# A change to a kernel

A Trainium2 kernel in raw Bass. Each change is traced through the code before it is run; then its result is given, and at the end why.

## The inputs

From the reference program:

~~~python
D_MODEL = 1024
BATCH = 1
SEQ = 256
DEPTH = 2
POOL_WINDOWS = (2, 4, 8, 16)
POOL_WIDTH = 512
POOL_GROUP = POOL_WIDTH // len(POOL_WINDOWS)
N_HEADS = 8
HEAD_DIM = 64
ATTN_WIDTH = N_HEADS * HEAD_DIM
MOBA_BLOCK = 256
MOBA_TOP_K = 3
Q_CHUNK = 64
ROPE_THETA = 10000.0
N_BRANCH = 2
IN_WIDTH = POOL_WIDTH + 3 * ATTN_WIDTH + N_BRANCH * D_MODEL
D_FF = 2816
EPS = 1e-6
NEG = -1e30
GDN_HEADS = 4
GDN_DK = 128
GDN_DV = 128
GDN_CONV = 4
GDN_CHUNK = 64
RET_HEADS = 4
RET_DK = 64
RET_DV = 128
RET_CHUNK = 64
DIL_HEADS = 4
DIL_DH = 128
DIL_PATTERNS = ((128, 1), (512, 4), (2048, 16))
DIFF_HEADS = 4
DIFF_DK = 64
DIFF_DV = 128
Q_BLOCK = 128
GDN_QK_W = GDN_HEADS * GDN_DK
GDN_V_W = GDN_HEADS * GDN_DV
GDN_CONV_W = 2 * GDN_QK_W + GDN_V_W
RET_QK_W = RET_HEADS * RET_DK
RET_V_W = RET_HEADS * RET_DV
IN0_SPLITS = (GDN_CONV_W, GDN_V_W, GDN_HEADS, GDN_HEADS, RET_QK_W, RET_QK_W, RET_V_W, RET_V_W)
IN0_W = sum(IN0_SPLITS)
MIX0_W = GDN_V_W + RET_V_W
def setup_inputs(seed=0):
    out = dict(first_inputs(seed))
    for name, value in second_inputs(seed + 1).items():
        if name != "x":
            out[name + "_2"] = value
    return out
def setup_inputs(seed=0):
    import zlib
    import numpy as np
    out = dict(_drawn_inputs(seed))
    spreads = {}
    factors = {'q_norm': 3.072,
     'k_norm': 2.902,
     'l0_ffn1_norm_2': 6.898,
     'l0_mix_norm_2': 3.474,
     'l0_gdn_norm_2': 8.0,
     'l0_ffn2_norm_2': 8.0,
     'l1_ffn1_norm_2': 8.0,
     'l1_mix_norm_2': 15.443,
     'l1_lambda_q1_2': 3.592,
     'l1_lambda_k1_2': 7.087,
     'l1_lambda_k2_2': 8.0,
     'l1_diff_norm_2': 200.0,
     'l1_ffn2_norm_2': 31.612,
     'final_norm_2': 24.286}
    for name, (base, spread) in spreads.items():
        noise = np.random.default_rng([zlib.crc32(name.encode()), seed]).standard_normal(out[name].shape)
        drawn = base * np.exp(spread * noise) if base else spread * noise
        out[name] = jnp.asarray(drawn.astype(out[name].dtype))
    for name, factor in factors.items():
        out[name] = (out[name] * factor).astype(out[name].dtype)
    return out
~~~

## The kernel

This version passes the check below. Parts that the changes do not touch are left out, as marked.

~~~python
from contextlib import ExitStack
import math
from concourse import mybir
F32 = mybir.dt.float32
F32R = mybir.dt.float32r
ALU = mybir.AluOpType
ACT = mybir.ActivationFunctionType
AX_X = mybir.AxisListType.X
P = 128
SEQ = 256
TT = SEQ // P
D = 1024
KT = D // P
DFF = 2816
# ... lines 15 to 17 left out
CH = 256
# ... lines 19 to 29 left out
NORMED = {"ffn": 0, "pool_attn": 0, "delta_ret": 0, "dil_diff": 0}
N_PARAMS = {"ffn": 0, "pool_attn": 8, "delta_ret": 14, "dil_diff": 6}
ROPES = {"ffn": 0, "pool_attn": 2, "delta_ret": 1, "dil_diff": 3}
QK_TURNS = {"ffn": 0, "pool_attn": 2, "delta_ret": 0, "dil_diff": 4}
O_TURNS = {"ffn": 0, "pool_attn": 0, "delta_ret": 4, "dil_diff": 4}
BT_SPLITS = {"ffn": 0, "pool_attn": 3, "delta_ret": 4, "dil_diff": 4}
TURNS = {"ffn": 1, "pool_attn": 2, "delta_ret": 1, "dil_diff": 1}
PRODUCTS = {"ffn": 1, "pool_attn": 3, "delta_ret": 1, "dil_diff": 1}
# ... lines 38 to 44 stand in the diff
TOKEN_PIECES = ((0, 3), (8, 9), (10, 11), (12, 13))
PIECES = {"ffn": 3 * NCH, "pool_attn": 24, "delta_ret": 18, "dil_diff": 16}
def build(nc, program, t):
# ... lines 48 to 54 left out
    round0 = starts(program, ROUNDS)
# ... lines 56 to 60 left out
    with ExitStack() as ctx:
        def sb(name, shape, dt=F32):
            return ctx.enter_context(nc.sbuf_tensor(name, shape, dt))
        def sem(name):
            return ctx.enter_context(nc.semaphore(name))
        bank = [ctx.enter_context(nc.psum_tensor(f"bank{i}", [P, 512], F32)) for i in range(8)]
# ... lines 67 to 70 left out
        xn = sb("xn", [P, TT, D])
        ident_gain = sb("ident_gain", [P, P + (len(program) + 1) * KT])
        ident, gain = ident_gain[:, 0:P], ident_gain[:, P:]
# ... lines 74 to 84 left out
        expsum = sb("expsum", [P, 2, TT, 8])
        negmax = sb("negmax", [P, 2, TT])
        hstat = sb("hstat", [P, 3, 16])
# ... lines 88 to 129 left out
        dve_step = sem("dve_step")
# ... lines 131 to 149 left out
        exp_done = sem("exp_done")
# ... lines 151 to 153 left out
        pt_done = sem("probs_transposed")
        pt_ready = sem("probs_transpose_ready")
        pv_done = sem("pv_done")
        o_ready = sem("attention_round_ready")
# ... lines 158 to 166 left out
            "rqk_turned", "rqk_ready", "rs_done", "rs_ready", "ro_done", "ro_ready", "half_normed", "vw_done", "vn_ready",
            "ds_done", "s_ready", "o_done", "gz_ready", "corner_zero")}
        ba_parts = sb("ba_parts", [P, KT, 16], F32R)
# ... lines 170 to 175 stand in the diff
        block = ctx.enter_context(nc.Block())
        norms = len(program) + 1
        normed0 = starts(program, NORMED)
# ... lines 179 to 181 left out
        def steps_of(p, first, shift):
            return [2 * (p - first) + tt + shift for tt in range(TT) if p >= first - 1 and 2 * (p - first) + tt + shift >= 0]
# ... lines 184 to 204 left out
        def retention_probs(h):
            buf = G["pr"] if h < 2 else G["decay_oa"]
            return buf[:, (h % 2) * 384:(h % 2) * 384 + 384]
        def psum3(b, k):
            return bank[b][:, :].rearrange("p (k q) -> p k q", k=k)
        A = carve(dict(probs=768, probs_t=768, u=1024, q=1024, k=1024, v=1024, sq=1024, rot=1024, qt=1024,
# ... lines 211 to 217 stand in the diff
                       rg=1024, decay_oa=1024, rt=1024, pr=768, mixed=512, inv_t=1024, prod1=512, inv_c=512,
                       ones=128, before=128, after=128, below=128, level=448, sides=448, ret=1024, rope=256,
                       gdn_norm=128, conv=48, alog_dt=8, ba=64, gates=64, e4=16, gc=8, scal=24))
# ... lines 221 to 227 left out
        upper_half, lower_half = slice(0, 64), slice(64, P)
        rstd_diag = G["rt"][:, 0:SEQ]
        rstd_row = gate[:, 0, :]
        at_m = mats(xn[:, 0, :])
        qk_m = mats(xn[:, 1, :])
        state = gate[:, :, :].rearrange("p t c -> p (t c)").rearrange("p (h e) -> p h e", h=4)
# ... lines 234 to 239 stand in the diff
                    (q_t[off:off + width, P:SEQ], k_t[off:off + width, 0:SEQ])]
        @block.sync
        def _(sp):
            def load_x(j):
                tt, cols = j // 2, slice((j % 2) * 512, (j % 2 + 1) * 512)
                sp.dma_start(x[:, tt, cols], t["x"][tt * P:(tt + 1) * P, cols]).then_inc(x_in[j], 16)
# ... lines 246 to 263 left out
            for i, j in enumerate((0, 1, 3)):
                tt, cols = j // 2, slice((j % 2) * 512, (j % 2 + 1) * 512)
                sp.wait_ge(final_ready[j], 1)
                sp.dma_start(t["out"][tt * P:(tt + 1) * P, cols], xn[:, tt, cols]).then_inc(stored, 16)
            sp.wait_ge(stored, 16 * 4)
        @block.gpsimd
        def _(pool):
# ... lines 271 to 278 left out
            def head_rstd(i, n, at=0):
                pool.wait_ge(hmean_ready, i + 1)
                nc.gpsimd.tensor_tensor(hstat[:, 2, at:at + n], hstat[:, 1, at:at + n], minus_half[:, 0:n], ALU.pow).then_inc(hrstd_ready, 1)
            def load_pool_attn(i):
                for name in A_PARAMS:
                    src = t["a_" + name][i] if name in ("pool_w", "pool_scale", "qk_norm") else t["a_" + name]
                    pool.dma_start(A[name], src.to_broadcast([P, 128]) if name == "qk_norm" else src).then_inc(params_in, 16)
                for tt in range(TT):
                    pool.dma_start(tok(A["gates"])[:, tt, :], t["a_b_gate"][i].to_broadcast([P, 2048])).then_inc(params_in, 16)
            def rotate_cq(k):
# ... lines 289 to 297 left out
                nc.gpsimd.tensor_tensor(q, q, rot, ALU.add).then_inc(cq_ready, 1)
            def norm_map(g, i, n):
                pool.wait_ge(exp_done, g + 1)
                pr = A["probs"][:, (g % 2) * 384:(g % 2) * 384 + 384]
                nc.gpsimd.tensor_tensor(expsum[:, 1, :, i], expsum[:, 0, :, i], A["minus_one"], ALU.pow).then_inc(sum_inverted, 1)
# ... lines 303 to 306 left out
            def load_dil_diff():
                for name in B_PARAMS:
                    src = t["b_" + name]
                    pool.dma_start(B[name], src.to_broadcast([P, src.shape[1]]) if src.shape[0] == 1 else src).then_inc(params_in, 16)
# ... lines 311 to 318 left out
            def delta_ret(k):
# ... lines 320 to 365 left out
        def _(act):
# ... lines 367 to 385 left out
            def squares(k):
                for tt in range(TT):
# ... lines 388 to 392 left out
                    nc.scalar.activation(xn[:, tt, :], x[:, tt, :], ACT.Square,
                                         accum_out=stat[:, 0, tt:tt + 1]).then_inc(ss_done, 1)
            def xt_high(turn, norm=None, halves=range(4)):
                for j in halves:
# ... lines 397 to 401 left out
                    if norm is None:
                        nc.scalar.activation(xt_hi[:, 4 * g:4 * g + 4, toks], psum3(4 + j, 4), ACT.Copy).then_inc(xt_hi_done, 1)
                        continue
                    for q in range(4):
# ... lines 406 to 409 left out
                        ins = nc.scalar.activation(xt_hi[:, 4 * g + q, toks], psum3(b, 4)[:, q, :], ACT.Copy,
                                                   scale=gain[:, c:c + 1])
# ... lines 412 to 414 left out
            def ffn(f, k):
                base = first_piece[k]
                def gates(c):
                    for tt in range(TT):
# ... lines 419 to 422 left out
                        nc.scalar.activation(gate[:, tt, :], up_bank(c, tt)[:, 0:CH], ACT.Silu, scale=stat[:, 2, tt:tt + 1]).then_inc(gate_ready, 1)
                def ht_high(c):
# ... lines 425 to 429 left out
                    nc.scalar.activation(hidden_parts(c)[0], hid_t.rearrange("p (k q) -> p k q", k=2),
                                         ACT.Copy).then_inc(ht_hi_done, 1)
# ... lines 432 to 437 left out
                def ahead(j, c):
# ... lines 439 to 445 left out
                    nc.scalar.activation(w_hi[s][:, :], w_raw[s][:, :], ACT.Copy).then_inc(hi_done, 1)
# ... lines 447 to 480 left out
            def take(k, j, dst, func=ACT.Copy, skipped=0):
                if j == 0:
                    act.wait_ge(rstd_ready, TT * (k + 1))
                for tt in range(TT):
# ... lines 485 to 493 stand in the diff
                ins.then_inc(exp_done, 1)
            def take_probs(g):
                act.wait_ge(pt_done, g + 1)
                if g >= 2:
                    act.wait_ge(pv_done, g - 1)
                nc.scalar.activation(A["probs_t"][:, (g % 2) * 384:(g % 2) * 384 + 384], bank[6][:, 0:384], ACT.Copy).then_inc(pt_ready, 1)
            def pair_high(src, dst):
                nc.scalar.activation(dst[0], psum3(src, 2), ACT.Copy).then_inc(bt_hi_done, 1)
            def bt_high(src, scale=None):
                for b in range(2):
                    for r in range(2):
                        ins = nc.scalar.activation(bt_hi[:, 2 * b + r, :], psum3(src + b, 2)[:, r, :], ACT.Copy,
                                                   scale=1.0 if scale is None else scale[:, 2 * b + r:2 * b + r + 1])
                ins.then_inc(bt_hi_done, 1)
            def pool_attn(k, i):
                n0, e0, g0 = first_piece[k], evac0[k], map0[k]
                u, q, kk, v = (tok(A[name]) for name in ("u", "q", "k", "v"))
                for p in range(PIECES["pool_attn"]):
# ... lines 512 to 514 left out
                    if p == 3:
                        take(k, 1, q)
                        act.wait_ge(act_evac, e0 + 4)
                        nc.scalar.activation(A["sq"], A["q"], ACT.Square).then_inc(hsq_done, 1)
# ... lines 519 to 522 left out
                    if p == 5:
# ... lines 524 to 526 left out
                        nc.scalar.activation(A["sq"], A["k"], ACT.Square).then_inc(hsq_done, 1)
# ... lines 528 to 544 left out
                    if p == 12:
                        act.wait_ge(pv_done, g0 + 4)
# ... lines 547 to 556 left out
            def delta_ret(k):
# ... lines 558 to 560 left out
                def take_channels(i):
# ... lines 562 to 566 left out
                    for c in range(4):
                        ins = nc.scalar.activation(co[i % 2][:, c, :], ct[i % 2][:, c, 3:259], ACT.Copy,
                                                   scale=G["conv"][:, (4 * i + c) * 4 + 3:(4 * i + c) * 4 + 4])
# ... lines 570 to 579 left out
                def take_tokens(i, b0, dst, func):
                    for tt in range(TT):
# ... lines 582 to 585 left out
                        nc.scalar.activation(dst[:, tt, :], bank[b0 + tt][:, :], func, scale=stat[:, 2, tt:tt + 1]).then_inc(act_evac, 1)
                def square_output(tt):
                    act.wait_ge(M["o_done"], tt + 1)
                    for h in range(4):
                        ins = nc.scalar.activation(head(G["rv"], 4 * tt + h), psum3(6 + tt, 4)[:, h, :], ACT.Square,
                                                   accum_out=hstat[:, 0, 4 * tt + h:4 * tt + h + 1])
                    ins.then_inc(hsq_done, 1)
                act.wait_ge(params_in, params_at(k))
                nc.scalar.activation(ba_parts[:, :, 0:8], G["ba"].rearrange("p (k c) -> p k c", k=KT), ACT.Copy).then_inc(M["ba_hi"], 1)
                act.wait_ge(rstd_ready, TT * (k + 1))
                for p in range(PIECES["delta_ret"]):
# ... lines 597 to 603 left out
                    if p == 1:
# ... lines 605 to 607 left out
                        nc.scalar.activation(gates[:, 48:56], gates[:, 40:48], ACT.Exp, scale=-1.0).then_inc(M["exps_ready"], 1)
# ... lines 609 to 621 left out
                    if p == 6:
# ... lines 623 to 629 left out
                        nc.scalar.activation(kc, co[0][:, :, P:SEQ], ACT.Copy, scale=-1.0).then_inc(M["kc_ready"], 1)
# ... lines 631 to 646 left out
                    if p == 12:
# ... lines 648 to 650 left out
                        nc.scalar.activation(G["rv"], G["rqk_ob"], ACT.Square).then_inc(hsq_done, 1)
                        act.wait_ge(M["u_done"], 1)
                        nc.scalar.activation(tok(G["u"])[:, 0, :], bank[4][:, :], ACT.Copy).then_inc(M["u_ready"], 1)
                        act.wait_ge(M["ds_done"], 1)
                        nc.scalar.activation(state.rearrange("p h e -> p (h e)"), bank[5][:, :], ACT.Copy).then_inc(M["s_ready"], 1)
                    if p == 13:
                        for pair, half in enumerate((first_half, second_half)):
                            act.wait_ge(ot_done, o_turn0[k] + 1 + pair)
                            pair_high(2 + pair, half)
                        act.wait_ge(M["v_done"], 1)
                        nc.scalar.activation(v_new.rearrange("p h e -> p (h e)"), bank[5][:, :], ACT.Copy).then_inc(M["vn_ready"], 1)
# ... lines 662 to 664 left out
                    if p == 15:
                        for pair, half in enumerate((beside, first_half)):
                            act.wait_ge(ot_done, o_turn0[k] + 3 + pair)
                            pair_high(4 + pair, half)
# ... lines 669 to 680 stand in the diff
                        turned_qk(c0 + 3, "ckt", 4, B)
                        act.wait_ge(ot_done, o_turn0[k] + 1)
                        pair_high(6, first_half)
                    if p == 12:
                        take_probs(g0 + 8)
                    if p == 13:
                        take_probs(g0 + 10)
                    ahead(n0 + p)
# ... lines 689 to 704 stand in the diff
                        turned_qk(c0, "qa", 4, B)
                    if p == 4:
                        turned_qk(c0 + 1, "dkt", 6, B)
                    if p == 11:
                        act.wait_ge(ot_done, o_turn0[k] + 2)
                        pair_high(7, second_half)
                        exp_map(g0 + 8, 0)
                        exp_map(g0 + 9, 1)
# ... lines 713 to 730 left out
            for k, kind in enumerate(program):
                if k == 0:
                    act.dma_start(ident_gain[:, 0:P + KT], t["ident_gain"]).then_inc(id_in, 16)
                    act.wait_ge(half_ready, 1)
                    nc.scalar.activation(hstat[:, 0, :], minus_half[:, :], ACT.Copy).then_inc(table_loaded, 1)
# ... lines 736 to 760 left out
            def square_half(j):
                act.wait_ge(x_ready, 4 * (norms - 2) + j + 1)
                nc.scalar.activation(mix[:, 4096 + j * 512:4608 + j * 512], x[:, j // 2, (j % 2) * 512:(j % 2 + 1) * 512], ACT.Square,
                                     accum_out=hstat[:, 0, j:j + 1]).then_inc(ss_done, 1)
            def scale_half(j):
                tt, cols = j // 2, slice((j % 2) * 512, (j % 2 + 1) * 512)
                act.wait_ge(final_gained, j + 1)
                act.wait_ge(rstd_ready, TT * (norms - 1) + tt + 1)
                nc.scalar.activation(xn[:, tt, cols], xn[:, tt, cols], ACT.Copy, scale=stat[:, 2, tt:tt + 1]).then_inc(final_ready[j], 1)
# ... lines 770 to 774 left out
            act.dma_start(t["out"][P:2 * P, 0:512], xn[:, 1, 0:512]).then_inc(stored, 16)
        @block.vector
        def _(dve):
            steps = [0]
            def link(ins):
                steps[0] += 1
                ins.then_inc(dve_step, 1)
                dve.wait_ge(dve_step, steps[0])
# ... lines 783 to 834 left out
            def ffn(f, k):
# ... lines 836 to 922 left out
            def finish(k, o):
# ... lines 924 to 928 left out
                def gain_half(j):
                    tt, cols = j // 2, slice((j % 2) * 512, (j % 2 + 1) * 512)
# ... lines 931 to 938 left out
                def scale_half(j):
                    tt, cols = j // 2, slice((j % 2) * 512, (j % 2 + 1) * 512)
# ... lines 941 to 959 left out
            def delta_ret(k):
# ... lines 961 to 1029 left out
                def decay_scores(h):
                    dve.wait_ge(M["rs_done"], h + 1)
                    pr = retention_probs(h)
# ... lines 1033 to 1042 left out
                def output_mean(tt):
                    dve.wait_ge(hsq_done, h0 + 3 + tt)
                    cols = slice(4 * tt, 4 * tt + 4)
# ... lines 1046 to 1064 left out
                for p in range(PIECES["delta_ret"]):
# ... lines 1066 to 1127 left out
                    if p == 4:
                        dve.wait_ge(act_evac, e0 + 2)
                        rope(heads(G["rqk_ob"]), heads(G["rg"]), tab[:, 0], tab[:, 1], 64).then_inc(qk_ready, 1)
# ... lines 1131 to 1184 left out
                add_to_x(k, out0[k], 1.0, n0 + last + 2, 2)
            def dil_diff(k):
                n0, e0, g0, rp = first_piece[k], evac0[k], map0[k], rope0[k]
# ... lines 1188 to 1211 stand in the diff
                    link(nc.vector.tensor_tensor(prods, pairs[:, :, 0], pairs[:, :, 1], ALU.mult))
                    nc.vector.tensor_reduce(lam[:, 0:2], prods, AX_X, ALU.add).then_inc(lam_sums, 1)
                    link(nc.vector.tensor_scalar(B["diff_norm"], B["diff_norm"], 1.0 - LAMBDA_INIT, None, ALU.mult))
                def lambda_factor():
                    dve.wait_ge(lam_exp, 1)
                    link(nc.vector.tensor_tensor(lam[:, 4:5], lam[:, 3:4], lam[:, 2:3], ALU.subtract))
                    link(nc.vector.tensor_scalar(lam[:, 5:6], lam[:, 4:5], -LAMBDA_INIT, None, ALU.add))
                def head_mean_square(h):
                    dve.wait_ge(hsq_done, head_norm0[k] + h + 1)
                    nc.vector.tensor_scalar(hstat[:, 1, 2 * h:2 * h + 2], hstat[:, 0, 2 * h:2 * h + 2], 1.0 / P, EPS,
# ... lines 1222 to 1229 stand in the diff
                last = PIECES["dil_diff"] - 1
                for p in range(last + 1):
                    if p == 13:
                        take_round(g0 + 9, 0, 2, x4[:, :, 0])
# ... lines 1234 to 1240 stand in the diff
                        dve.wait_ge(params_in, params_at(k))
                        lambda_sums()
                        rotate("dq", 0, tab, 64)
                    if p == 2:
                        lambda_factor()
                    if p == 3:
                        dve.wait_ge(qk_ready, rp + 1)
# ... lines 1248 to 1266 stand in the diff
                        soft(g0 + 8, DIL_SCALE, B["mask_dil"])
                        soft(g0 + 9, DIL_SCALE, B["mask_dil"])
                        pair_low(bt0[k] + 1, 7, second_half)
                        ahead(n0 + p)
                    if p == 12:
                        soft(g0 + 10, DIL_SCALE, B["mask_dil"])
                        soft(g0 + 11, DIL_SCALE, B["mask_dil"])
# ... lines 1274 to 1290 left out
            def head_mean(c, sq, n, w, scale, eps):
                dve.wait_ge(hsq_done, c + 1)
                link(nc.vector.tensor_reduce(hstat[:, 0, 0:n], sq.rearrange("p (n w) -> p n w", w=w), AX_X, ALU.add))
                nc.vector.tensor_scalar(hstat[:, 1, 0:n], hstat[:, 0, 0:n], scale, eps, ALU.mult, ALU.add).then_inc(hmean_ready, 1)
            def head_scale(c, n, w, x3):
                dve.wait_ge(hrstd_ready, c + 1)
                link(nc.vector.tensor_tensor(x3, x3, hstat[:, 2, 0:n].unsqueeze(2).broadcast_to([P, n, w]), ALU.mult))
            def rope(x, rot, cos, sin, w):
                h, n = w // 2, x.shape[2]
                b = lambda v: v.unsqueeze(2).broadcast_to([P, TT, n, v.shape[2]])
                nc.vector.tensor_tensor(rot[:, :, :, 0:h], x[:, :, :, h:w], b(sin[:, :, 0:h]), ALU.mult)
# ... lines 1302 to 1312 stand in the diff
                nc.vector.tensor_reduce(negmax[:, g % 2, 0:1], pr[:, 0:P], AX_X, ALU.max, negate=True)
                nc.vector.tensor_reduce(negmax[:, g % 2, 1:2], pr[:, P:3 * P], AX_X, ALU.max, negate=True).then_inc(max_ready, 1)
            def take_round(last_map, i0, n, out):
                dve.wait_ge(pv_done, last_map + 1)
                link(nc.vector.reciprocal(expsum[:, 1, :, i0:i0 + n], expsum[:, 0, :, i0:i0 + n]))
                w = 512 // (TT * n)
                nc.vector.tensor_tensor(out, bank[7][:, :].rearrange("p (t n w) -> p t n w", t=TT, n=n),
                                        expsum[:, 1, :, i0:i0 + n].unsqueeze(3).broadcast_to([P, TT, n, w]),
                                        ALU.mult).then_inc(o_ready, 1)
# ... lines 1322 to 1335 left out
            def pool_attn(k, i):
# ... lines 1337 to 1341 left out
                def rotate(which, name):
                    head_scale(c0 + which, 16, 64, A[name].rearrange("p (n w) -> p n w", w=64))
                    rope(heads(A[name]), heads(A["rot"]), rg[:, which, 0], rg[:, which, 1], 64).then_inc(qk_ready, 1)
                last = PIECES["pool_attn"] - 1
                for p in range(last + 1):
# ... lines 1347 to 1369 left out
                    if p in (9, 11, 13, 15):
                        j = (p - 1) // 2
                        for tt in range(TT):
# ... lines 1373 to 1377 left out
                            nc.vector.scalar_tensor_tensor(out=gs, in0=bank[2 * (j % 2) + tt][:, :], scalar=stat[:, 2, tt:tt + 1],
                                                           in1=gs, op0=ALU.mult, op1=ALU.add).then_inc(gate_added, 1)
                    if p == 17:
                        dve.wait_ge(gates_ready, 2 * i + 1)
                        for j in range(4):
                            tt, cols = j // 2, slice((j % 2) * 512, (j % 2 + 1) * 512)
                            half_done(o0, j, n0 + 17)
                            nc.vector.tensor_tensor(xn[:, tt, cols], bank[j][:, :], gates[:, tt, cols], ALU.mult).then_inc(branch_ready, 1)
                            if j == 1:
                                ahead(n0 + p)
                    if p == 19:
                        dve.wait_ge(gates_ready, 2 * i + 2)
                        for j in range(4):
                            tt, cols = j // 2, slice((j % 2) * 512, (j % 2 + 1) * 512)
# ... lines 1392 to 1431 left out
        def _(pe):
# ... lines 1433 to 1470 left out
            def ffn(f, k, n0):
# ... lines 1472 to 1625 left out
            def turn_probs(g):
                if g >= 1:
                    pe.wait_ge(pt_ready, g)
                for c in range(3):
                    ins = nc.tensor.transpose(bank[6][:, c * P:(c + 1) * P],
                                              A["probs"][:, (g % 2) * 384 + c * P:(g % 2) * 384 + (c + 1) * P], ident[:, :])
                ins.then_inc(pt_done, 1)
            def values(g, j, n, vs, rounds_before):
                pe.wait_ge(pt_ready, g + 1)
                if j == 0 and rounds_before:
                    pe.wait_ge(o_ready, rounds_before)
                w = 512 // (TT * n)
                pt = A["probs_t"][:, (g % 2) * 384:(g % 2) * 384 + 384]
                nc.tensor.matmul(bank[7][:, j * w:(j + 1) * w], pt[:, 0:P], vs[0], start=True, stop=True)
                out = bank[7][:, 256 + j * w:256 + (j + 1) * w]
                nc.tensor.matmul(out, pt[:, P:2 * P], vs[0], start=True, stop=False)
                nc.tensor.matmul(out, pt[:, 2 * P:3 * P], vs[1], start=False, stop=True).then_inc(pv_done, 1)
            def values_of_pair(g, bank_half, v0, v1):
                pe.wait_ge(pt_ready, g + 2)
                for tt, (k0, lo) in enumerate(((0, 0), (SEQ, P))):
                    for odd in range(2):
                        out = bank[7][64 * odd:64 * odd + 64, bank_half * SEQ + lo:(bank_half + 1) * SEQ]
                        turned = A["probs_t"][:, odd * 384 + k0:odd * 384 + k0 + SEQ - lo]
# ... lines 1649 to 1652 left out
            def pool_attn(k, i):
# ... lines 1654 to 1735 left out
            def delta_ret(k):
# ... lines 1737 to 1740 left out
                sq = G["u"].rearrange("p (c q) -> p c q", c=4)
# ... lines 1742 to 1822 left out
                def retention_outputs():
                    for h in range(4):
                        pr, cols = retention_probs(h), slice(h * P, (h + 1) * P)
# ... lines 1826 to 1853 left out
                def channels_piece(i, half):
# ... lines 1855 to 1859 left out
                    for c in range(4):
                        out = psum3(b0 + c // 2, 2)[:, c % 2, :]
                        for q in range(4):
                            kt_ = 4 * half + q
                            cols = slice(q * 512 + c * P, q * 512 + (c + 1) * P)
# ... lines 1865 to 2010 left out
            def dil_diff(k):
                n0, e0, g0, r0, c0, rp = first_piece[k], evac0[k], map0[k], round0[k], turned0[k], rope0[k]
                mapped = lambda name: B[name].rearrange("p (c q) -> p c q", c=4)
# ... lines 2014 to 2036 stand in the diff
                        pe.wait_ge(qkt_ready, c0 + 3)
                        pe.wait_ge(qk_ready, rp + 3)
                        turn_heads(tok(B["ck"]), 4).then_inc(qkt_done, 1)
                    if (p, tt) == (11, 1):
                        pe.wait_ge(diff_normed, 4)
                        turn_pair(xn, 6, 7)
# ... lines 2043 to 2045 left out
                for p in range(12):
# ... lines 2047 to 2049 left out
                    if p == 5:
                        pe.wait_ge(qk_ready, rp + 2)
                        turn_heads(tok(B["dk"]), 6).then_inc(qkt_done, 1)
                    chunk_piece(k, n0 + p, j, p % 2, lambda tt, p=p: with_tile(p, tt))
                    if p == 3:
                        pe.wait_ge(qk_ready, rp + 1)
                        turn_heads(tok(B["dq"]), 4).then_inc(qkt_done, 1)
                    if p == 10:
                        pe.wait_ge(s_masked, g0 + 8)
                        pe.wait_ge(cq_ready, 1)
                        turn_heads(tok(B["cq"]), 4).then_inc(qkt_done, 1)
                def before(tt):
                    pe.wait_ge(act_evac, e0 + 10 + 2 * tt)
                def between(i, tt, h):
                    slot = 4 * i + 2 * tt + h
                    if slot == 1:
                        pe.wait_ge(exp_done, g0 + 9)
                        turn_probs(g0 + 8)
                    if slot == 2:
                        pe.wait_ge(exp_done, g0 + 10)
# ... lines 2070 to 2076 left out
                    if slot == 4:
                        pe.wait_ge(exp_done, g0 + 11)
                        turn_probs(g0 + 10)
                        dil_values(1)
                    if slot == 5:
                        pe.wait_ge(exp_done, g0 + 12)
# ... lines 2083 to 2094 stand in the diff
                product(n0 + 12, 4, in_heads, before, lambda i, tt: heads_ready(k, i, tt), None, between)
            def zero_products(n):
                for _ in range(n):
# ... lines 2098 to 2101 left out
            seen = {"pool_attn": 0}
# ... lines 2103 to 2121 left out
def ffn_pieces(w_up, w_down):
    import numpy as np
    ups = []
    for c in range(NCH):
        cols = np.r_[c * CH:(c + 1) * CH, DFF + c * CH:DFF + (c + 1) * CH]
# ... lines 2127 to 2192 left out
def kernel(**inputs):
# ... lines 2194 to 2199 left out
    second = lambda i, mixer: [ffn_pieces(a[f"l{i}_ffn1_w_up_2"], a[f"l{i}_ffn1_w_down_2"]),
# ... lines 2201 to 2232 left out
~~~

## The check

Each version is built for the chip and then run in the instruction-level simulator with its race detector on. The run must end, and the outputs must be finite and agree with the reference within bounds. A version can fail by a data race, a semaphore race, a deadlock, NaN or inf, wrong values, a read of memory that it has not written, or a refusal by the build. The simulator fills memory that was never written with NaN and refuses most reads of bytes that still belong to an earlier tile.

## Change 1, to the kernel above

~~~diff
--- before.py
+++ after.py
@@ -38,7 +38,7 @@
 CHUNKS = {"ffn": 0, "pool_attn": 8, "delta_ret": 4, "dil_diff": 6}
 ACT_EVACS = {"ffn": 0, "pool_attn": 8, "delta_ret": 8, "dil_diff": 12}
 MAPS = {"ffn": 0, "pool_attn": 8, "delta_ret": 0, "dil_diff": 12}
-ROUNDS = {"ffn": 0, "pool_attn": 0, "delta_ret": 0, "dil_diff": 6}
+ROUNDS = {"ffn": 0, "pool_attn": 0, "delta_ret": 0, "dil_diff": 2}
 HEAD_NORMS = {"ffn": 0, "pool_attn": 2, "delta_ret": 4, "dil_diff": 4}
 PROGRAM = ["ffn", "pool_attn", "ffn"] * 2 + ["ffn", "delta_ret", "ffn", "ffn", "dil_diff", "ffn"]
 CONV_PIECES = (1, 4, 6)
@@ -170,6 +170,7 @@
         lam_sums = sem("lambda_sums")
         lam_exp = sem("lambda_exponentials")
         diff_normed = sem("diff_normed")
+        maps_merged = sem("two_maps_of_head_merged")
         mean_ready = sem("mean_square_ready")
         rstd_ready = sem("rstd_ready")
         half_ready = sem("minus_half_ready")
@@ -211,7 +212,7 @@
                        kt=1024, gates=4096, pool_w=512, pool_scale=4, qk_norm=128, pool_mean=1536,
                        mask=384, rope=256, rope_g=512, qa=1024, minus_one=2))
         B = carve(dict(probs=768, probs_t=768, cq=1024, ck=1024, cv=1024, dq=1024, dk=1024, dv=1024, rot=1024, rot_q=1024,
-                       cqt=1024, ckt=1024, qa=1024, dkt=1024, diff=1024, sq=1024, prod=256,
+                       cqt=1024, ckt=1024, qa=1024, dkt=1024, probs_odd=768, sq=1024, prod=256,
                        mask=384, mask_dil=384, rope=256, rope_wide=512, lambdas=256, diff_norm=128, lam=8))
         B_PARAMS = ("mask", "mask_dil", "rope", "rope_wide", "lambdas", "diff_norm")
         G = carve(dict(ct_co=4120, kd=512, kc=512, qdt=512, u=1024, vb=1024, gz=1024, rqk_ob=1024, rv=1024,
@@ -234,6 +235,9 @@
         v_new = hid[:, :, :].rearrange("p t c -> p (t c)").rearrange("p (h e) -> p h e", h=4)
         A_PARAMS = ("pool_w", "pool_scale", "qk_norm", "pool_mean", "mask", "rope")
         tok = lambda v, d=512: v.rearrange("p (t d) -> p t d", t=TT)
+        def diff_map(i):
+            pair = B["probs_odd" if i // 2 % 2 else "probs"]
+            return pair[:, (i % 2) * 384:(i % 2) * 384 + 384]
         heads = lambda v, w=64: v.rearrange("p (t h d) -> p t h d", t=TT, d=w)
         def causal_map(q_t, k_t, off=0, width=P):
             return [(q_t[off:off + width, 0:P], k_t[off:off + width, 0:P]),
@@ -485,9 +489,9 @@
                     chunk_tile(k, j, tt, skipped)
                     nc.scalar.activation(dst[:, tt, :], bank[2 * (j % 2) + tt][:, :], func,
                                          scale=stat[:, 2, tt:tt + 1] if late[k] else 1.0).then_inc(act_evac, 1)
-            def exp_map(g, i):
+            def exp_map(g, i, pr=None):
                 act.wait_ge(max_ready, g + 1)
-                pr = A["probs"][:, (g % 2) * 384:(g % 2) * 384 + 384]
+                pr = A["probs"][:, (g % 2) * 384:(g % 2) * 384 + 384] if pr is None else pr
                 for tt, cols in enumerate((slice(0, P), slice(P, 3 * P))):
                     ins = nc.scalar.activation(pr[:, cols], pr[:, cols], ACT.Exp, bias=negmax[:, g % 2, tt:tt + 1],
                                                accum_out=expsum[:, 0, tt, i:i + 1])
@@ -669,12 +673,18 @@
             def dil_diff(k):
                 n0, g0, c0 = first_piece[k], map0[k], turned0[k]
                 order = ("dq", "dk", "dv", "cq", "ck", "cv")
-                d4, sq = heads(B["diff"], P), B["sq"].rearrange("p (n w) -> p n w", w=P)
+                sq = B["sq"].rearrange("p (n w) -> p n w", w=P)
+                def take_merged(m):
+                    act.wait_ge(pt_done, g0 + 2 * m + 2)
+                    act.wait_ge(pv_done, g0 + 2 * max(m - 1, 0))
+                    nc.scalar.activation(B["probs_t"][:, (m % 2) * 384:(m % 2) * 384 + 384], bank[6][:, 0:384], ACT.Copy).then_inc(pt_ready, 2)
                 def square_head(h):
-                    act.wait_ge(o_ready, round0[k] + h + 1)
+                    act.wait_ge(pv_done, g0 + 2 * h + 2)
                     for tt in range(TT):
                         c = 2 * h + tt
-                        ins = nc.scalar.activation(sq[:, c, :], d4[:, tt, h], ACT.Square, accum_out=hstat[:, 0, c:c + 1])
+                        at = tt * SEQ + (h % 2) * P
+                        ins = nc.scalar.activation(sq[:, c, :], bank[7][:, at:at + P], ACT.Square, scale=expsum[:, 1, tt, 2 * h:2 * h + 1],
+                                                   accum_out=hstat[:, 0, c:c + 1])
                     ins.then_inc(hsq_done, 1)
                 for p in range(PIECES["dil_diff"]):
                     if p == 11:
@@ -689,16 +699,17 @@
                     if p == 2:
                         act.wait_ge(lam_sums, 1)
                         nc.scalar.activation(B["lam"][:, 2:4], B["lam"][:, 0:2], ACT.Exp).then_inc(lam_exp, 1)
-                    for step in steps_of(p, 6, 1):
-                        if 2 <= step < 10:
-                            take_probs(g0 + step - 2)
-                        if step < 8:
-                            exp_map(g0 + step, step)
-                        if step in (5, 7, 9):
-                            square_head((step - 5) // 2)
+                    if 6 <= p < 10:
+                        exp_map(g0 + 2 * p - 11, 2 * p - 11, diff_map(2 * p - 11))
+                    if 8 <= p < 11:
+                        square_head(p - 8)
+                    if 7 <= p < 11:
+                        take_merged(p - 7)
+                    if 5 <= p < 9:
+                        exp_map(g0 + 2 * p - 10, 2 * p - 10, diff_map(2 * p - 10))
                     if p == 10:
+                        square_head(3)
                         turned_qk(c0 + 2, "cqt", 4, B)
-                        square_head(3)
                     if p % 2 and p < 12:
                         take(k, p // 2, tok(B[order[p // 2]]))
                     if p == 3:
@@ -1188,24 +1199,23 @@
                 tab = B["rope"].rearrange("p (c t d) -> p c t d", c=2, t=TT)
                 tab_wide = B["rope_wide"].rearrange("p (c t d) -> p c t d", c=2, t=TT)
                 lam = B["lam"]
-                d4 = heads(B["diff"], P)
                 x4 = xn[:, :, 0:512].rearrange("p t (r n w) -> p t r n w", r=2, n=2)
                 def rotate(name, j, tables, w):
                     dve.wait_ge(act_evac, e0 + 2 * j + 2)
                     rope(heads(B[name], w), heads(B["rot"], w), tables[:, 0], tables[:, 1], w).then_inc(qk_ready, 1)
-                def take_pair(h):
-                    dve.wait_ge(pv_done, g0 + 2 * h + 2)
-                    i = 2 * h
+                def diff_soft(i):
+                    soft(g0 + i, 0.125, B["mask"], diff_map(i), g0 + 2 * max(i // 2 - 1, 0))
+                def merge_maps(m):
+                    dve.wait_ge(exp_done, g0 + 2 * m + 2)
+                    i = 2 * m
                     link(nc.vector.reciprocal(expsum[:, 1, :, i:i + 2], expsum[:, 0, :, i:i + 2]))
                     second = expsum[:, 1, :, i + 1]
-                    link(nc.vector.tensor_scalar(second, second, lam[:, 5:6], None, ALU.mult))
-                    for tt in range(TT):
-                        prod = B["prod"][:, tt * P:(tt + 1) * P]
-                        link(nc.vector.tensor_scalar(prod, bank[7][:, tt * 256 + P:tt * 256 + 256],
-                                                     expsum[:, 1, tt, i + 1:i + 2], None, ALU.mult))
-                        ins = nc.vector.scalar_tensor_tensor(out=d4[:, tt, h], in0=bank[7][:, tt * 256:tt * 256 + P],
-                                                             scalar=expsum[:, 1, tt, i:i + 1], in1=prod, op0=ALU.mult, op1=ALU.add)
-                    ins.then_inc(o_ready, 1)
+                    link(nc.vector.scalar_tensor_tensor(out=second, in0=second, scalar=lam[:, 5:6], in1=expsum[:, 0, :, i], op0=ALU.mult, op1=ALU.mult))
+                    one, two = diff_map(i), diff_map(i + 1)
+                    for tt, cols in enumerate((slice(0, P), slice(P, 3 * P))):
+                        ins = nc.vector.scalar_tensor_tensor(out=one[:, cols], in0=two[:, cols], scalar=expsum[:, 1, tt, i + 1:i + 2],
+                                                             in1=one[:, cols], op0=ALU.mult, op1=ALU.add)
+                    ins.then_inc(maps_merged, 1)
                 def lambda_sums():
                     pairs = B["lambdas"].rearrange("p (m w d) -> p m w d", m=2, w=2)
                     prods = B["prod"][:, 0:128].rearrange("p (m d) -> p m d", m=2)
@@ -1222,8 +1232,11 @@
                                             ALU.mult, ALU.add).then_inc(hmean_ready, 1)
                 def norm_head(h):
                     dve.wait_ge(hrstd_ready, head_norm0[k] + h + 1)
+                    both = hstat[:, 2, 2 * h:2 * h + 2]
+                    link(nc.vector.tensor_tensor(both, both, expsum[:, 1, :, 2 * h], ALU.mult))
                     for tt in range(TT):
-                        ins = nc.vector.scalar_tensor_tensor(out=xn[:, tt, 512 + h * P:512 + (h + 1) * P], in0=d4[:, tt, h],
+                        at = tt * SEQ + (h % 2) * P
+                        ins = nc.vector.scalar_tensor_tensor(out=xn[:, tt, 512 + h * P:512 + (h + 1) * P], in0=bank[7][:, at:at + P],
                                                              scalar=hstat[:, 2, 2 * h + tt:2 * h + tt + 1], in1=B["diff_norm"],
                                                              op0=ALU.mult, op1=ALU.mult)
                     ins.then_inc(diff_normed, 1)
@@ -1234,7 +1247,9 @@
                     if p == 14:
                         pair_low(bt0[k] + 3, 5, first_half)
                     if 6 <= p < 10:
-                        soft(g0 + 2 * p - 11, 0.125, B["mask"])
+                        diff_soft(2 * p - 11)
+                    if p in (9, 10):
+                        norm_head(p - 9)
                     if p not in (11, last):
                         ahead(n0 + p)
                     if p == 1:
@@ -1248,19 +1263,15 @@
                         rotate("dk", 1, tab, 64)
                     if p == 10:
                         rotate("ck", 4, tab_wide, P)
-                    for step in steps_of(p, 6, 1):
-                        if step < 8 and step % 2 == 0:
-                            soft(g0 + step, 0.125, B["mask"])
-                        if step in (4, 6, 8, 10):
-                            take_pair((step - 4) // 2)
-                        if step in (6, 8, 10):
-                            head_mean_square((step - 6) // 2)
-                        if step == 9:
-                            norm_head(0)
-                            norm_head(1)
+                    if 8 <= p < 11:
+                        head_mean_square(p - 8)
+                    if 6 <= p < 10:
+                        merge_maps(p - 6)
+                    if 5 <= p < 9:
+                        diff_soft(2 * p - 10)
                     if p == 10:
+                        norm_head(2)
                         head_mean_square(3)
-                        norm_head(2)
                         norm_head(3)
                     if p == 11:
                         pair_low(bt0[k], 6, first_half)
@@ -1302,11 +1313,12 @@
                 link(nc.vector.tensor_tensor(rot[:, :, :, h:w], x[:, :, :, 0:h], b(sin[:, :, h:w]), ALU.mult))
                 link(nc.vector.tensor_tensor(x, x, b(cos), ALU.mult))
                 return nc.vector.tensor_tensor(x, x, rot, ALU.add)
-            def soft(g, scale, mask):
-                pr = A["probs"][:, (g % 2) * 384:(g % 2) * 384 + 384]
+            def soft(g, scale, mask, pr=None, turned=None):
+                pr = A["probs"][:, (g % 2) * 384:(g % 2) * 384 + 384] if pr is None else pr
+                turned = g - 1 if turned is None else turned
                 dve.wait_ge(s_done[g % 2], g // 2 + 1)
                 if g >= 2:
-                    dve.wait_ge(pt_done, g - 1)
+                    dve.wait_ge(pt_done, turned)
                 nc.vector.scalar_tensor_tensor(out=pr, in0=bank[4 + g % 2][:, 0:384], scalar=scale, in1=mask,
                                                op0=ALU.mult, op1=ALU.add).then_inc(s_masked, 1)
                 dve.wait_ge(s_masked, g + 1)
@@ -2014,23 +2026,36 @@
                 dv, cv = tok(B["dv"]), tok(B["cv"])
                 def diff_scores(m):
                     scores_of_pair(g0 + m, mapped("qa")[:, m // 2], mapped("dkt")[:, m // 2])
+                def turn_merged_maps(m):
+                    pe.wait_ge(maps_merged, m + 1)
+                    pe.wait_ge(pt_ready, g0 + 2 * m)
+                    for c in range(3):
+                        ins = nc.tensor.transpose(bank[6][:, c * P:(c + 1) * P], diff_map(2 * m)[:, c * P:(c + 1) * P], ident[:, :])
+                    ins.then_inc(pt_done, 2)
                 def diff_values(m):
-                    values(g0 + m, m % 2, 2, [dv[:, tt, (m // 2) * P:(m // 2 + 1) * P] for tt in range(TT)], r0 + m // 2)
+                    pe.wait_ge(pt_ready, g0 + 2 * m + 2)
+                    if m >= 2:
+                        pe.wait_ge(diff_normed, m - 1)
+                    pt = B["probs_t"][:, (m % 2) * 384:(m % 2) * 384 + 384]
+                    v0, v1 = (dv[:, tt, m * P:(m + 1) * P] for tt in range(TT))
+                    at = (m % 2) * P
+                    nc.tensor.matmul(bank[7][:, at:at + P], pt[:, 0:P], v0, start=True, stop=True)
+                    out = bank[7][:, SEQ + at:SEQ + at + P]
+                    nc.tensor.matmul(out, pt[:, P:2 * P], v0, start=True, stop=False)
+                    nc.tensor.matmul(out, pt[:, 2 * P:3 * P], v1, start=False, stop=True).then_inc(pv_done, 2)
                 def dil_scores(m):
                     scores(g0 + 8 + m, causal_map(mapped("cqt")[:, m], mapped("ckt")[:, m]))
                 def dil_values(m):
-                    values(g0 + 8 + m, m % 2, 2, [cv[:, tt, m * P:(m + 1) * P] for tt in range(TT)], r0 + 4 + m // 2)
+                    values(g0 + 8 + m, m % 2, 2, [cv[:, tt, m * P:(m + 1) * P] for tt in range(TT)], r0 + m // 2)
                 def with_tile(p, tt):
-                    step = 2 * (p - 6) + tt + 1
-                    if step == 0:
+                    if (p, tt) == (5, 1):
                         pe.wait_ge(qkt_ready, c0 + 2)
-                    if 2 <= step < 10:
-                        pe.wait_ge(exp_done, g0 + step - 1)
-                        turn_probs(g0 + step - 2)
-                    if 0 <= step < 8 and step % 2 == 0:
-                        diff_scores(step)
-                    if 3 <= step < 11:
-                        diff_values(step - 3)
+                    if 5 <= p < 9 and tt == 1:
+                        diff_scores(2 * p - 10)
+                    if 7 <= p < 11 and tt == 0:
+                        turn_merged_maps(p - 7)
+                    if 7 <= p < 11 and tt == 1:
+                        diff_values(p - 7)
                     if (p, tt) == (11, 0):
                         pe.wait_ge(diff_normed, 2)
                         turn_pair(xn, 4, 6)
@@ -2083,12 +2108,12 @@
                         turn_probs(g0 + 11)
                     if slot == 6:
                         dil_values(2)
-                        pe.wait_ge(o_ready, r0 + 5)
+                        pe.wait_ge(o_ready, r0 + 1)
                         turn_pair(xn, 0, 4)
                     if slot == 7:
                         dil_values(3)
                     if slot == 8:
-                        pe.wait_ge(o_ready, r0 + 6)
+                        pe.wait_ge(o_ready, r0 + 2)
                         turn_pair(xn, 2, 5)
                     if i == 3:
                         turn_early(k + 1, 2 * tt + h)
~~~

### Trace

1. Hunks in order.
 - ROUNDS goes from 6 to 2.
 - Semaphore `maps_merged` is new.
 - Carve B loses `diff` (1024) and gains `probs_odd` (768).
 - `diff_map` picks `probs` or `probs_odd`.
 - `exp_map` takes a buffer.
 - ScalarE gets `take_merged` (bank 6 to `probs_t`, `pt_ready` +2) and a `square_head` that reads bank 7.
 - The ScalarE piece schedule is rewritten.
 - VectorE: `merge_maps` replaces `take_pair`, and `norm_head` reads bank 7.
 - The VectorE schedule is rewritten, and `soft` takes a buffer and a count.
 - TensorE gets `turn_merged_maps` (`pt_done` +2), `diff_values` (`pv_done` +2), new slots and new round counts.

2. Space and names. B shrinks by 256 columns. `prod` remains for `lambda_sums`. `diff_map` is defined after B, and no printed use of `d4` remains in `dil_diff`. This closes.

3. Arithmetic. `second` becomes r2 * lam5 * s1, and `one` becomes P1 + second * P2. Both `square_head` and `norm_head` multiply by r1 = `expsum[:, 1, :, 2h]`. The result is r1*P1 + lam5*r2*P2, and lam5 is exp2 - exp1 - LAMBDA_INIT, the negative lambda. Masked entries stay zero. `both` and `expsum[:, 1, :, 2 * h]` are each [P, 2]. A `link` stands between the factor and its use, as the Trainium skill's VectorE page requires for a same-engine read after write. Values agree.

4. Map buffers. Maps 0,1 use `probs`, 2,3 `probs_odd`, 4,5 `probs`, 6,7 `probs_odd`.
 - `diff_soft(4)` waits `pt_done` g0+2, which is `turn_merged_maps(0)`. `diff_soft(6)` waits g0+4, which is turn 1.
 - Map 5's buffer was last read by `merge_maps(0)`, earlier on VectorE, and `diff_soft(5)` waits `pt_done` g0+2, which is `turn_merged_maps(0)`, itself behind `maps_merged` 1.
 - The dilated `soft(g0+8)` waits g0+7. With steps of 2 this means g0+8, so all turns are done.
 These close.

5. Does `negmax[:, g % 2]` get overwritten before its exponential? `diff_soft(2)` runs at p=6 after `merge_maps(0)`, which waits `exp_done` g0+2, so maps 0 and 1 are finished. At p=7 `diff_soft(3)` follows the same wait, and `diff_soft(4)` follows `merge_maps(1)` with g0+4. Closed.

6. `probs_t` and bank 6. `take_merged(2)` reuses slot 0 after `pv_done` g0+2, and `take_merged(3)` reuses slot 1 after g0+4. `turn_merged_maps(m)` waits `pt_ready` g0+2m, so bank 6 was emptied. `take_probs(g0+8)` waits pv g0+7, which means 8. `turn_probs(g0+8)` waits `pt_ready` g0+8. The totals stay at 8, so the later counts are right.

7. Rounds. With r0=0, `dil_values(0)` skips its `o_ready` wait. TensorE has already passed `pe.wait_ge(diff_normed, 4)` at (11,1), so bank 7's readers for the differential heads are done, and the later readers of `turn_pair(xn, 6, 7)` are waited for through `bt_lo_done` before `dil_values(0)`. `dil_values(2)` waits 1, and the turns wait 1 and 2. Closed.

8. Deadlock, by hand.
 - (7,0) needs `maps_merged` 1 from VectorE p=6, which needs exponential 1 at ScalarE p=6.
 - (8,0) needs merge 1, from exponential 3 at p=7.
 - (9,1) needs `diff_normed` 1, from `norm_head(0)` at p=9. Its mean was made at p=8 from values 0 at (7,1).
 - (10,1) needs `diff_normed` 2, from `norm_head(1)` at the head of p=10, whose square waits pv g0+4 from (8,1).
 - `square_head(3)` waits g0+8 from (10,1), and ScalarE reaches it after `take_merged(3)`, which (10,1) needs.
 No cycle appears in the printed lines. Pool's order of `head_rstd` is left out.

9. Same bytes of bank 7. Heads 0 and 2 use columns 0:128 and 256:384; heads 1 and 3 use 128:256 and 384:512. `diff_values(2)` waits `diff_normed` 1 and `diff_values(3)` waits 2, so no byte is overwritten early. `start=True` clears bits, not data, and each accumulation group closes before the next opens. Values survive.

10. Is bank 7 shared by two engines at one time? The Trainium skill's PSUM page says that two engines in one bank and quadrant collide even at disjoint columns, reads against reads included. The removed `take_pair` was the only reader of the differential heads' values in bank 7, and the next round waited for its `o_ready`. Now take head 3: `diff_values(3)` waits `pt_ready` g0+8 and `diff_normed` 2. `norm_head(2)` reads bank 7 after `hrstd_ready` for head 2, which follows `square_head(2)`. Does any wait order the two? `take_merged(3)` depends on `turn_merged_maps(3)`, hence on `maps_merged` 4 at p=9, and on ScalarE's earlier `square_head(2)`; none of these follows `norm_head(2)`. In the other direction `norm_head(2)` needs nothing from pv g0+8. They are unordered.

11. Can they really meet? After `square_head(2)` ScalarE copies 384 columns and TensorE then issues three matmuls. Meanwhile VectorE runs `head_mean_square(2)`, Pool one tiny `pow`, and VectorE one tiny multiply and two reads of bank 7. Both chains start from the same event with similar lengths, although `rotate("ck")` may delay VectorE.

12. Other pairs of the same kind. `norm_head(0)` against `diff_values(1)`: the latter waits only `pt_ready` g0+4, the former only `hrstd_ready`. `norm_head(1)` has no order with `diff_values(2)`. `square_head(3)` on ScalarE waits pv g0+8 and may read bank 7 while VectorE is in `norm_head(2)`. By contrast `square_head(0)` against `diff_values(1)` is ordered, since `take_merged(1)` follows the square on ScalarE's FIFO.

13. Weighing. Values, counts, buffers and progress hold. The remaining fault is bank 7 held by TensorE and VectorE without an order, a possible collision rather than an overwritten byte. The check counts a PSUM bank conflict as a data race, so that is the forecast. Doubt remains over whether it is judged by order or by actual overlap.

Verdict before the run: it fails with a data race (chance of passing: 45 in 100).

### Result

The version failed with a data race.

~~~text
PsumBankConflict: PSUM bank conflict (core 0): DVE READ(bank7) and the earlier PE WRITE(bank7) both use PSUM bank 7, partitions 0-31, and nothing orders them: the earlier instruction is PE instruction #8239 and engine DVE is only synchronized with PE instructions through #8236.
Prior Instruction I-11391 :  PE Matmult out=[dt.float32@bank7_set+384:[[512, 128], [1, 128]]] in=[dt.float32@mix_set+7296:[[22016, 128], [1, 128]], dt.float32@mix_set+1408:[[22016, 128], [1, 128]]] start_tensor_calc=False stop_tensor_calc=True tile_size=(128, 128) tile_position=(0, 0)  update:S[pv_done]+=2
Current Instruction I-4605 : DVE TensorScalarPtr wait:S[dve_step]>=66 out=[dt.float32@xn_set+512:[[2048, 128], [1, 128]]] in=[dt.float32@bank7_set:[[512, 128], [1, 128]], dt.float32@hstat_set+32:[[48, 128], [1, 1]], dt.float32@mix_set+17664:[[22016, 128], [1, 128]]] op0=AluOpType.mult reverse0=False op1=AluOpType.mult reverse1=False apply_transpose=False is_tensor_scalar_addr=False is_scalar_tensor_tensor=True is_tensor_tensor_scan=False negate_second_output=False 
~~~

## Trying a fix

Step 12 found this pair. The write at `bank7_set+384` is `diff_values(1)`, PE #8239; the DVE read into `xn_set+512` is `norm_head(0)`, synchronized only through PE #8236. `norm_head(1)` and `norm_head(2)` need the same cure, and `square_head(3)` meets `norm_head(2)`. Each head must leave bank 7 before the next values.

~~~diff
--- before.py
+++ after.py
@@ -1249,6 +1249,4 @@
                     if 6 <= p < 10:
                         diff_soft(2 * p - 11)
-                    if p in (9, 10):
-                        norm_head(p - 9)
                     if p not in (11, last):
                         ahead(n0 + p)
@@ -1266,4 +1264,5 @@
                     if 8 <= p < 11:
                         head_mean_square(p - 8)
+                        norm_head(p - 8)
                     if 6 <= p < 10:
                         merge_maps(p - 6)
@@ -1271,5 +1270,4 @@
                         diff_soft(2 * p - 10)
                     if p == 10:
-                        norm_head(2)
                         head_mean_square(3)
                         norm_head(3)
@@ -2035,6 +2033,6 @@
                 def diff_values(m):
                     pe.wait_ge(pt_ready, g0 + 2 * m + 2)
-                    if m >= 2:
-                        pe.wait_ge(diff_normed, m - 1)
+                    if m >= 1:
+                        pe.wait_ge(diff_normed, m)
                     pt = B["probs_t"][:, (m % 2) * 384:(m % 2) * 384 + 384]
                     v0, v1 = (dv[:, tt, m * P:(m + 1) * P] for tt in range(TT))
~~~

Bank 7 now runs values, square, norm for one head before the next head's values, so TensorE, ScalarE and VectorE are ordered there. The new risk is a deadlock: `diff_values(1)` at (8,1) needs `norm_head(0)`, now at p=8, which needs Pool's `head_rstd` and VectorE's `ahead(n0 + 8)`, both partly left out. `diff_scores(6)` is issued before that wait, and no printed cycle appears. A pass is likely. Chance of passing: 80 in 100.

The patched version passed the check.

The run confirms that `pe.wait_ge(diff_normed, m)` orders bank 7 from head to head without a deadlock; the patched version was not run on a chip. This cures the fault for all pairs of step 12 and keeps the merged maps and the direct reads. It gives up the overlap of one head's norm with the next head's values, which was the fault itself; the square already came before those values, as step 12 shows for head 0. The earlier place of `norm_head(0)` and `norm_head(1)` was not tested alone, so its need is not proven.

## Why change 1 failed

The deciding rule is in the message and on the Trainium skill's PSUM page: two engines must be kept apart by bank × quadrant, whatever the columns.

Before the change VectorE's `take_pair` was the only reader of the differential heads' values in bank 7, and it ended in `o_ready`, for which the next head's first values waited. The square and the norm read its result from `diff` in SBUF, so they needed no order with TensorE's writes. With the change `norm_head(0)` reads bank 7 itself, and `diff_values(1)` skips the `diff_normed` wait because of `if m >= 2`, so nothing orders the two.

A chip is exposed too: that page records error 1004 and wrong data on a real overlap. Whether this pair overlaps in time is not run.

The trace in hindsight. The forecast was right. Step 10 decided it with the bank × quadrant rule, and step 12 named the reported pair.

The result settles step 13's doubt: the message says "nothing orders them", so missing order is enough. Step 11's "similar lengths" was an estimate, and chip timing remains not run. Step 8 noted left-out Pool lines. The patched version asks for more than step 8 traced, since `diff_values(1)` at (8,1) already waits for `norm_head(0)`, and it still ends, which supports the finding of no cycle. The further pairs in step 12, `norm_head(1)` with `diff_values(2)` and `square_head(3)` with `norm_head(2)`, are ordered in the patched version by the same wait.

To carry over. When a change makes an engine read a PSUM bank directly instead of an SBUF copy, check that each such read is ordered with every other engine's access to that bank and quadrant, including writes to disjoint columns and a first round that skips its wait.
